# A change to a kernel

A Trainium2 kernel in raw Bass. Each change is traced through the code before it is run; then its result is given, and at the end why.

## The inputs

From the reference program:

~~~python
D_MODEL = 1024
BATCH = 1
SEQ = 256
DEPTH = 2
N_MIXERS = 2
HEAD_DIM = 64
N_Q_HEADS = D_MODEL // HEAD_DIM
N_KV_HEADS = N_Q_HEADS // 4
GQA_GROUP = N_Q_HEADS // N_KV_HEADS
WINDOW = 128
BLOCK = 128
REL_BUCKETS = 32
REL_MAX_DIST = 128
QKV_DIM = (N_Q_HEADS + 2 * N_KV_HEADS) * HEAD_DIM
CHUNK = 128
D_FFN_SG = 6 * D_MODEL
D_GATE = D_FFN_SG // 2
N_SG_GROUPS = 8
SG_GROUP_DIM = D_GATE // N_SG_GROUPS
N_KEYS = 128
N_EXPERTS = N_KEYS * N_KEYS
PEER_HEADS = 8
PEER_TOPK = 16
D_KEY = 256
D_HALF = D_KEY // 2
TOKEN_CHUNK = 128
NORM_EPS = 1e-6
LN_EPS = 1e-5
N_ATTN_LAYERS = (DEPTH + N_MIXERS - 1) // N_MIXERS
N_SG_LAYERS = DEPTH // N_MIXERS
kernel_name = "hybrid_swa_gmlp_peer_encoder"
_drawn_inputs = setup_inputs
def setup_inputs(seed: int = 0) -> dict:
    key = jax.random.key(seed)
    ks = jax.random.split(key, 20)
    nrm = jax.random.normal
    f32 = jnp.float32
    return {
        "x": nrm(ks[0], (BATCH, SEQ, D_MODEL), f32),
        "rel_table": 0.5 * nrm(ks[1], (REL_BUCKETS, N_Q_HEADS), f32),
        "mix_norm_g": 1.0 + 0.05 * nrm(ks[2], (DEPTH, D_MODEL), f32),
        "attn_w_in": nrm(ks[3], (N_ATTN_LAYERS, D_MODEL, QKV_DIM), f32) * D_MODEL ** -0.5,
        "attn_w_out": nrm(ks[4], (N_ATTN_LAYERS, N_Q_HEADS * HEAD_DIM, D_MODEL), f32) * (N_Q_HEADS * HEAD_DIM) ** -0.5,
        "attn_sink": 0.5 * nrm(ks[5], (N_ATTN_LAYERS, N_Q_HEADS), f32),
        "sg_w_in": nrm(ks[6], (N_SG_LAYERS, D_MODEL, D_FFN_SG), f32) * D_MODEL ** -0.5,
        "sg_ln_g": 1.0 + 0.05 * nrm(ks[7], (N_SG_LAYERS, D_GATE), f32),
        "sg_ln_b": 0.02 * nrm(ks[8], (N_SG_LAYERS, D_GATE), f32),
        "sg_w_spatial": nrm(ks[9], (N_SG_LAYERS, N_SG_GROUPS, CHUNK, CHUNK), f32) * CHUNK ** -0.5,
        "sg_b_spatial": 1.0 + 0.02 * nrm(ks[10], (N_SG_LAYERS, N_SG_GROUPS, CHUNK), f32),
        "sg_w_out": nrm(ks[11], (N_SG_LAYERS, D_GATE, D_MODEL), f32) * D_GATE ** -0.5,
        "ffn_norm_g": 1.0 + 0.05 * nrm(ks[12], (DEPTH, D_MODEL), f32),
        "peer_w_query": nrm(ks[13], (DEPTH, D_MODEL, PEER_HEADS * D_KEY), f32) * D_MODEL ** -0.5,
        "peer_sub_keys": nrm(ks[14], (DEPTH, PEER_HEADS, 2, N_KEYS, D_HALF), f32) * D_HALF ** -0.5,
        "peer_down": nrm(ks[15], (DEPTH, N_EXPERTS, D_MODEL), f32) * D_MODEL ** -0.5,
        "peer_up": nrm(ks[16], (DEPTH, N_EXPERTS, D_MODEL), f32) * PEER_HEADS ** -0.5,
        "final_norm_g": 1.0 + 0.05 * nrm(ks[17], (D_MODEL,), f32),
    }
def setup_inputs(seed=0):
    import zlib
    import numpy as np
    out = dict(_drawn_inputs(seed))
    spreads = {}
    factors = {}
    for name, (base, spread) in spreads.items():
        noise = np.random.default_rng([zlib.crc32(name.encode()), seed]).standard_normal(out[name].shape)
        drawn = base * np.exp(spread * noise) if base else spread * noise
        out[name] = __import__('jax').numpy.asarray(drawn.astype(out[name].dtype))
    for name, factor in factors.items():
        out[name] = (out[name] * factor).astype(out[name].dtype)
    return out
~~~

## The kernel

This version passes the check below. Parts that the changes do not touch are left out, as marked.

~~~python
from contextlib import ExitStack
import numpy as np
import concourse.bass as bass
from concourse import mybir
F32 = mybir.dt.float32
F32R = mybir.dt.float32r
BF16 = mybir.dt.bfloat16
U16 = mybir.dt.uint16
U32 = mybir.dt.uint32
ALU = mybir.AluOpType
ACT = mybir.ActivationFunctionType
AX = mybir.AxisListType
P = 128
D = 1024
T = 256
TT = T // P
KD = D // P
DEPTH = 2
HEADS, DH = 16, 64
PAIRS = HEADS // 2
# ... lines 21 to 23 left out
FT = FF // P
PH, TOPK, NK = 8, 16, 128
ITEMS = TT * PH
WIDE, NARROW = 4, 4
CAND = WIDE * TOPK + (TOPK - WIDE) * NARROW
HALF = NK // 2
SLOT = 7
# ... lines 31 to 37 stand in the diff
LOWEST = -3.0e38
GROUP = 4
RAW = 4
SPLIT = 4
AHEAD = 2
# ... lines 43 to 64 left out
def build(nc, x, attn_units, sg_units, query_units, down_units, up_units, sub_keys, rel_table, bucket_map, sink,
# ... lines 66 to 69 left out
    with ExitStack() as ctx:
        def sb(name, shape, dt=F32):
            return ctx.enter_context(nc.sbuf_tensor(name, shape, dt))
        def sem(name):
            return ctx.enter_context(nc.semaphore(name))
        x_hi = sb("x_hi", [P, KD, T], F32R)
        x_lo = sb("x_lo", [P, KD, T], F32R)
        raw = [sb(f"raw{s}", [P, D]) for s in range(RAW)]
        w_hi = [sb(f"w_hi{s}", [P, D], F32R) for s in range(SPLIT)]
        w_lo = [sb(f"w_lo{s}", [P, D], F32R) for s in range(SPLIT)]
        l_hi = [sb(f"l_hi{s}", [P, T], F32R) for s in range(GROUP)]
        l_lo = [sb(f"l_lo{s}", [P, T], F32R) for s in range(GROUP)]
        ident = sb("ident", [P, P])
# ... lines 83 to 90 left out
        gains = sb("gains", [P, 2 * DEPTH, KD])
        stat = sb("stat", [P, 8, 2])
# ... lines 93 to 97 left out
        HI = HALF * T
# ... lines 99 to 102 left out
        scaled = part(HI + 8192, TT * D).rearrange("p (t d) -> p t d", t=TT)
# ... lines 104 to 153 left out
            return product, same
        gain_row = part(HI + 10240, D)
        psum = ctx.enter_context(nc.psum_tensor("psum", [P, 8, 512], F32))
        y = [psum[:, 2 * t:2 * t + 2, :] for t in range(TT)]
# ... lines 158 to 163 stand in the diff
        used = sem("used")
        p1_read = sem("p1_read")
        l_hi_done = sem("l_hi_done")
        l_lo_done = sem("l_lo_done")
        x_landed = sem("x_landed")
        y_done = sem("y_done")
        h_done = sem("h_done")
# ... lines 171 to 175 left out
        gain_landed = sem("gain_landed")
        made = sem("made")
        ms_done = sem("ms_done")
        rstd_done = sem("rstd_done")
        scaled_done = sem("scaled_done")
        turned = sem("turned")
        xh_done = sem("xh_done")
        xl_done = sem("xl_done")
# ... lines 184 to 212 left out
        added = [[sem(f"added{n}_{t}") for t in range(TT)] for n in range(DEPTH)]
# ... lines 214 to 219 left out
        out_done = sem("out_done")
        out_stored = sem("out_stored")
        unit0, p10 = [], []
        at, pt = 0, 0
        for layer in range(DEPTH):
# ... lines 225 to 227 left out
            at = e["up"] + NK
# ... lines 229 to 233 left out
        l0 = [dict(mix=0, up=PAIRS), dict(mix=PAIRS + NK, up=PAIRS + NK + FT)]
        block = ctx.enter_context(nc.Block())
        @block.sync
        def _(sp):
            def load(n, source, i=0):
                if not (isinstance(i, int) and n < RAW):
                    sp.wait_ge(lo_done, i * GROUP + (n - RAW + 1))
                sp.dma_start(raw[n % RAW][:, :], source).then_inc(landed[n % RAW], 16)
            def stream(first, count, source):
# ... lines 243 to 248 left out
                with sp.Fori(start, passes) as i:
                    for c in range(GROUP):
                        load(first + c, source(i, c), i)
            def rows(a):
                return lambda i, c: a[bass.ds(i * GROUP + c, 1)].rearrange("o p n -> (o p) n")
            for t in range(TT):
                sp.dma_start(h[:, t, :], x[t * P:(t + 1) * P, :]).then_inc(x_landed, 16)
            sp.dma_start(table[0:BUCKETS, :], rel_table).then_inc(table_landed, 16)
            sp.dma_start(bucket_sb[0:BUCKETS + 1, :], bucket_map).then_inc(table_landed, 16)
            for layer in range(DEPTH):
                u = unit0[layer]
                stream(u["mix"], MIX_UNITS[layer], rows((attn_units, sg_units)[layer]))
                stream(u["query"], QUERY_UNITS, rows(query_units[layer]))
                stream(u["down"], NK, rows(down_units[layer]))
                def up_weights(c, i):
                    load(u["up"] + c, up_units[layer][:, bass.ds((i * GROUP + c) * D, D)], i)
                def up_gates(c, i):
                    sp.wait_ge(gated_up, i * GROUP + (layer * NK + c - G_TILES + 1))
                    sp.dma_start(g_t[c][:, :], gates[layer][bass.ds(i * GROUP + c, 1), :, :].rearrange("o p t -> (o p) t")
# ... lines 268 to 270 left out
                sp.wait_ge(added[layer][0], 16 * PH * TOPK)
                for c in range(GROUP):
                    sp.dma_start(g_t[c][:, 0:P], gates[layer][c, :, 0:P]).then_inc(g_landed[c], 16)
                sp.wait_ge(added[layer][1], 16 * PH * TOPK)
                for c in range(GROUP):
                    sp.dma_start(g_t[c][:, P:T], gates[layer][c, :, P:T]).then_inc(g_second[c], 16)
                with sp.Fori(1, NK // GROUP) as i:
# ... lines 278 to 287 stand in the diff
            pool.wait_ge(made, 1)
            pool.memset(neg_half[:, :], -0.5).then_inc(made, 1)
            pool.wait_ge(made, 2)
            pool.memset(table[BUCKETS:BUCKETS + 1, :], 1.0).then_inc(made, 1)
            pool.wait_ge(made, 3)
            pool.affine_select(out=ident[:, :], in_=ident[:, :], compare_op=ALU.not_equal, fill=1.0,
# ... lines 294 to 299 left out
            pool.dma_start(gains[:, :, :], mix_g).then_inc(const_landed, 16)
            pool.dma_start(sink_in, sink.partition_broadcast(P)).then_inc(const_landed, 16)
            n = [0]
            def root(t):
                n[0] += 1
                if n[0] > 1:
                    pool.wait_ge(rstd_done, n[0] - 1)
                pool.wait_ge(ms_done, n[0])
                pool.tensor_tensor(stat[:, 1, t], stat[:, 0, t], neg_half[:, t], ALU.pow).then_inc(rstd_done, 1)
            def roots():
                for t in range(TT):
                    root(slice(t, t + 1))
            def load_keys(layer):
                pool.dma_start(keys_t.rearrange("p n k -> p (n k)"), sub_keys[layer]).then_inc(keys_landed, 16)
            def clear(layer, chunks, at):
                for q in chunks:
                    pool.wait_ge(used, at(q))
# ... lines 317 to 338 left out
            pool.wait_ge(used, 8)
            load_keys(0)
            pool.wait_ge(made, 7)
            for layer in range(DEPTH):
                if layer == 0:
                    clear(0, range(NK // ZERO_UNITS), lambda q: 7 + 13 * q // 32)
                else:
                    roots()
                    at = unit0[1]["mix"]
# ... lines 348 to 351 left out
                pool.wait_ge(h_done, 4 * (2 * layer + 1))
                pool.dma_start(h_kept, h.rearrange("p t d -> p (t d)")).then_inc(h_stored, 16)
                scatter(layer)
                up = unit0[layer]["up"]
                if layer == 0:
                    at = up + HALF
                    for q in range(4):
                        c = slice(q * FF // 4, (q + 1) * FF // 4)
                        for where, what in ((g_bc[:, c], ln_g[c].partition_broadcast(P)),
# ... lines 361 to 363 left out
                            pool.wait_ge(used, at)
                            pool.dma_start(where, what).then_inc(sg_landed, 16)
                            at += 3
                    for q in range(4):
                        c = slice(q * FF // 4, (q + 1) * FF // 4)
                        pool.wait_ge(used, at)
                        pool.dma_start(bsp.rearrange("p j q -> p (j q)")[:, c], b_spatial[c].partition_broadcast(P)
                                       ).then_inc(sg_landed, 16)
                        at += 3
                    pool.wait_ge(used, up + KEYS_COLUMN + 16 * NK // T)
                    load_keys(1)
                for t in range(TT):
                    pool.wait_ge(used, up + H_COLUMN + (t + 1) * (D // T))
                    pool.dma_start(h[:, t, :], h_kept[:, t * D:(t + 1) * D]).then_inc(h_landed, 16)
                if layer:
                    pool.dma_start(gain_row, final_g.partition_broadcast(P)).then_inc(gain_landed, 16)
            roots()
        @block.scalar
        def _(act):
            def split_hi(n, i=0, group=GROUP):
                turns = group // RAW
                act.wait_ge(landed[n % RAW], i * (16 * turns) + 16 * (n // RAW + 1))
# ... lines 386 to 411 stand in the diff
            act.copy(bias_row_sb[0:HEADS, :], psum[0:HEADS, 0, :]).then_inc(bias_row_done, 1)
# ... lines 413 to 420 stand in the diff
                        split_hi(j + AHEAD)
                        act.wait_ge(used, j + 1)
                        act.copy(k_t[:, j, :], p1[0]).then_inc(p1_read, 1)
                    split_hi(2 + AHEAD)
                    split_hi(3 + AHEAD)
                    act.wait_ge(used, 4)
                    for t in range(TT):
                        act.copy(v_at[:, t, :], pg[t][:, 0:256]).then_inc(v_read, 1)
                    split_hi(4 + AHEAD)
                    def take_queries(j, unit, i=0):
                        act.wait_ge(used, i * GROUP + (unit + 1))
                        if j or not isinstance(i, int):
                            act.wait_ge(sc_done, i * 2 + j)
                        act.copy(q_back, p1[0].rearrange("p (b q) -> p b q", b=2)).then_inc(p1_read, 1)
# ... lines 435 to 440 left out
                    def take_turned(j, b, i=0):
                        act.wait_ge(pt_done, i * 4 + (2 * j + b + 1))
                        if not (j == 0 and isinstance(i, int)):
                            act.wait_ge(pv_done, i * 2 + j)
                        act.copy(prob_t[b][:, :, ::-1], psum[:, 5, :].rearrange("p (n q) -> p n q", n=4)
                                 ).then_inc(pt_read, 1)
                    take_queries(0, 4)
                    split_hi(5 + AHEAD)
# ... lines 449 to 451 left out
                    def pair(j, i=0):
# ... lines 453 to 466 left out
                        if uw:
                            act.wait_ge(used, i * GROUP + (uw + 1))
# ... lines 469 to 477 left out
                else:
                    with act.Fori(0, 3) as i:
                        for c in range(2):
                            for n in range(4):
                                split_hi(u["mix"] + 4 * c + n + AHEAD, i, 8)
                            act.wait_ge(used, i * 8 + (u["mix"] + 4 * c + 4))
                            for t in range(TT):
                                act.activation(v_sg[:, t, bass.ds(i * 1024 + 512 * c, 512)],
                                               psum[:, 2 * c + t, :], ACT.Gelu_apprx_tanh).then_inc(zv_read, 1)
                    m = u["mix"] + SG_V_UNITS
                    def tile(j, i=0):
                        first = j == 0 and isinstance(i, int)
                        un = m if first else m + 2 * j - 1
                        split_hi(un + AHEAD, i)
                        act.wait_ge(used, i * GROUP + (un + 1))
                        if not (first or (j == 1 and isinstance(i, int))):
                            act.wait_ge(gated_done, i * 2 + (j - 1))
                        act.activation(u_t[j % 2], p1[j % 2], ACT.Gelu_apprx_tanh).then_inc(p1_read, 1)
                        act.wait_ge(gated_done, i * 2 + (j + 1))
                        if not (first or (j == 1 and isinstance(i, int))):
                            act.wait_ge(used, i * GROUP + (m + 2 * j - 1))
                        act.copy(l_hi[j % 2][:, :], gated[j % 2]).then_inc(l_hi_done, 1)
                        if not first:
                            split_hi(m + 2 * j + AHEAD, i)
                    tile(0)
                    tile(1)
                    tile(2)
                    with act.Fori(0, (FT - 4) // 2) as i:
                        tile(3, i)
# ... lines 507 to 513 stand in the diff
                    act.activation(vals[:, item % 2, :], top1[:, item % 2, :], ACT.Exp, bias=least[:, item % 2:item % 2 + 1],
                                   accum_out=sums[:, item % 2:item % 2 + 1]).then_inc(exp_done, 1)
                def names(item):
                    t, head = item % TT, item // TT
                    act.wait_ge(found, ITEMS * layer + item + 1)
                    act.activation(ids2[:, :, :], chosen.rearrange("p (k o) -> p k o", o=1).broadcast_to([P, TOPK, 2]),
                                   ACT.Copy, scale=1.0 / T)
                    act.activation(ids[:, t, head, :], chosen, ACT.Copy, scale=1.0 / T)
                    act.activation(address[:, TOPK * item:TOPK * item + TOPK], chosen, ACT.Identity, bias=token[:, 0:1]
                                   ).then_inc(named, 1)
                for c in range(QUERY_UNITS):
                    split_hi(u["query"] + c + AHEAD)
                    act.wait_ge(used, u["query"] + c + 1)
                    act.copy(q_p[c % 2], p1[c % 2]).then_inc(p1_read, 1)
# ... lines 528 to 538 left out
                def evict(n, i=0, group=GROUP):
                    act.wait_ge(used, i * group + (u["down"] + n + 1))
                    act.activation(acts[:, bass.ds(i * group + n, 1), :], p1[n % 2].rearrange("p (o t) -> p o t", o=1),
# ... lines 542 to 552 left out
                def operand_hi(n, i=0):
                    act.wait_ge(gated_up, i * GROUP + (NK * layer + n + 1))
                    act.wait_ge(used, i * GROUP + (u["up"] + n - 3))
                    act.copy(l_hi[n % GROUP][:, :].rearrange("p (o t) -> p o t", o=1),
                             acts[:, bass.ds(i * GROUP + n, 1), :]).then_inc(l_hi_done, 1)
                for n in range(searched, NK):
# ... lines 559 to 561 left out
                    split_hi(u["down"] + n + AHEAD)
# ... lines 563 to 568 left out
                split_hi(u["up"] + 2)
                first_operand_hi(2)
                split_hi(u["up"] + 3)
# ... lines 572 to 575 left out
                split_hi(u["up"] + 4)
                operand_hi(4)
                split_hi(u["up"] + 5)
                with act.Fori(1, NK // GROUP - 1) as i:
# ... lines 580 to 591 stand in the diff
            def step(ins):
                own.inc(ins)
                dve.wait_ge(d, own.value())
            def split_lo(n, i=0, group=GROUP):
# ... lines 596 to 639 stand in the diff
                    step(dve.tensor_scalar(neg_sink, sink_in, -1.0, None, ALU.mult))
                norm_parts(2 * layer)
                if layer == 0:
                    for n in range(5):
                        split_lo(n + AHEAD)
                    dve.wait_ge(bias_landed, 16)
                    def scores_of(j, i=0):
                        own_pair = neg_sink[:, bass.ds(i * 4 + 2 * j, 2)]
                        dve.wait_ge(sc_done, i * 2 + (j + 1))
                        for b in range(2):
                            pr = prob[j % 2][b]
                            if not (j < 2 and isinstance(i, int)):
                                dve.wait_ge(pt_done, i * 4 + (2 * j - 3 + b))
                            step(dve.scalar_tensor_tensor(
                                out=pr, in0=psum[:, 6:8, T * b:T * b + T], scalar=DH ** -0.5,
                                in1=bias[:, bass.ds(i * 4 + 2 * j, 2), P * (1 - b):P * (1 - b) + T],
                                op0=ALU.mult, op1=ALU.add))
                            step(dve.tensor_reduce(sm[:, b, 0, :], pr, AX.X, ALU.max))
                            step(dve.scalar_tensor_tensor(out=sm[:, b, 1, :], in0=sm[:, b, 0, :], scalar=-1.0, in1=own_pair,
                                                          op0=ALU.mult, op1=ALU.min))
                            dve.tensor_tensor(sm[:, b, 3, :], sm[:, b, 1, :], own_pair, ALU.subtract).then_inc(nm_done, 1)
# ... lines 661 to 669 left out
                    def pair(j, i=0):
# ... lines 671 to 680 left out
                        dve.tensor_tensor(l_lo[0][:, :], pv, l_hi[0][:, :].bitcast(F32), ALU.subtract
                                          ).then_inc(l_lo_done, 1)
# ... lines 683 to 695 left out
                else:
# ... lines 697 to 707 left out
                    dve.tensor_scalar(stat[:, 0, :], stat[:, 3:5, 1], LN_EPS, None, ALU.add).then_inc(ms_done, 1)
                    dve.wait_ge(rstd_done, 7)
# ... lines 710 to 730 left out
                    def tile(j, i=0, last=False):
                        first = j == 0 and isinstance(i, int)
                        s = j % 2
                        un = m if first else m + 2 * j - 1
                        split_lo(un + AHEAD, i)
                        dve.wait_ge(mixed, i * 2 + (j + 1))
                        if not (j < 2 and isinstance(i, int)):
                            dve.wait_ge(l_hi_done, i * 2 + (l0[1]["mix"] + j - 1))
                        step(dve.tensor_tensor(gated[s].rearrange("p (c q) -> p c q", c=TT),
                                               pg[s][:, 0:T].rearrange("p (c q) -> p c q", c=TT),
                                               bsp[:, bass.ds(i * 2 + j, 1), :].broadcast_to([P, TT, P]), ALU.add))
                        dve.wait_ge(p1_read, i * 2 + (p["mix"] + j + 1))
                        dve.tensor_tensor(gated[s], gated[s], u_t[s], ALU.mult).then_inc(gated_done, 1)
                        if not last:
                            centred = centre_v(j + 1, i)
                        dve.wait_ge(l_hi_done, i * 2 + (l0[1]["mix"] + j + 1))
                        dve.tensor_tensor(l_lo[s][:, :], gated[s], l_hi[s][:, :].bitcast(F32), ALU.subtract
                                          ).then_inc(l_lo_done, 1)
                        if not last:
                            scale_v(j + 1, centred, i)
                        if not first:
                            split_lo(m + 2 * j + AHEAD, i)
# ... lines 753 to 756 left out
                    with dve.Fori(0, (FT - 4) // 2) as i:
                        own.loop(i, 6)
                        tile(3, i)
                        tile(4, i)
# ... lines 761 to 768 stand in the diff
                    return own.value()
                def after(m):
                    dve.wait_ge(d, m)
                    dve.sem_inc(passed, 1)
# ... lines 773 to 798 left out
                def candidates(item, m):
                    first, second = top2[:, item % 2, 0, :], top2[:, item % 2, 1, :]
# ... lines 801 to 1005 left out
                def gate(n, i=0):
                    dve.wait_ge(g_landed[n % G_TILES], i * 16 + 16 * (layer * NK // G_TILES + n // G_TILES + 1))
                    a = acts[:, bass.ds(i * GROUP + n, 1), :]
                    dve.tensor_tensor(a, a, g_t[n % G_TILES][:, :].rearrange("p (o t) -> p o t", o=1), ALU.mult
                                      ).then_inc(gated_up, 1)
                def operand_lo(n, i=0):
                    dve.wait_ge(l_hi_done, i * GROUP + (l0[layer]["up"] + n + 1))
                    dve.tensor_tensor(l_lo[n % GROUP][:, :].rearrange("p (o t) -> p o t", o=1), acts[:, bass.ds(i * GROUP + n, 1), :],
                                      l_hi[n % GROUP][:, :].bitcast(F32).rearrange("p (o t) -> p o t", o=1), ALU.subtract).then_inc(l_lo_done, 1)
                def first_gate(n):
                    dve.wait_ge(g_landed[n], 16 * (layer * NK // G_TILES + 1))
                    dve.tensor_tensor(acts[:, n, 0:P], acts[:, n, 0:P], g_t[n][:, 0:P], ALU.mult).then_inc(gated_first, 1)
# ... lines 1018 to 1021 left out
                def second_gate(n):
                    dve.wait_ge(g_second[n], 16 * (layer + 1))
                    dve.tensor_tensor(acts[:, n, P:T], acts[:, n, P:T], g_t[n][:, P:T], ALU.mult).then_inc(gated_up, 1)
                def second_operand_lo(n):
                    dve.wait_ge(l_hi_done, l0[layer]["up"] + n + 1)
                    dve.tensor_tensor(l_lo[n][:, P:T], acts[:, n, P:T], l_hi[n][:, P:T].bitcast(F32), ALU.subtract
                                      ).then_inc(l_lo_done, 1)
# ... lines 1029 to 1033 left out
                split_lo(u["up"] + 2)
                first_operand_lo(2)
                split_lo(u["up"] + 3)
# ... lines 1037 to 1042 left out
                gate(4)
                split_lo(u["up"] + 4)
                gate(5)
                operand_lo(4)
                split_lo(u["up"] + 5)
                with dve.Fori(1, NK // GROUP - 1) as i:
                    for c in range(GROUP):
# ... lines 1050 to 1069 stand in the diff
                pe.matmul(out_ap, hi_s, hi_m, start=start, stop=False)
                pe.matmul(out_ap, hi_s, lo_m, start=False, stop=False)
                return pe.matmul(out_ap, lo_s, hi_m, start=False, stop=stop)
            def transposed(n, bank, read, i=0, group=GROUP, norm=None):
                s = n % SPLIT
# ... lines 1075 to 1085 stand in the diff
                tok = slice(t * P, t * P + P)
                for b in range(2):
                    col = slice(512 * b, 512 * b + 512)
                    ins = three(psum[:, 2 * t + b, :], l_hi[s_l][:, tok], l_lo[s_l][:, tok], w_hi[s][:, col], w_lo[s][:, col],
                                first, last)
                    if last and 2 * t + b < 3:
                        ins.then_inc(y_done, 1)
                return ins
            def rows(n, s_l, operands, first, last, i=0, group=GROUP):
                pe.wait_ge(lo_done, i * group + (n + 1))
# ... lines 1096 to 1112 stand in the diff
                      ).then_inc(bias_row_pe, 1)
            for layer in range(DEPTH):
                u, p = unit0[layer], p10[layer]
                norm_turn(2 * layer)
                if layer == 0:
                    transposed(0, 0, None, norm=0)
                    transposed(1, 0, 1)
                    for n in (2, 3):
                        pe.wait_ge(lo_done, n + 1)
                        for kk in range(4):
                            k = 4 * (n - 2) + kk
                            c = slice(256 * kk, 256 * kk + 256)
                            for t in range(TT):
                                tok = slice(t * P, t * P + P)
                                ins = three(pg[t][:, 0:256], x_hi[:, k, tok], x_lo[:, k, tok], w_hi[n][:, c], w_lo[n][:, c],
                                            k == 0, k == KD - 1)
                        ins.then_inc(used, 1)
                    transposed(4, 0, 2)
                    pe.wait_ge(v_read, TT)
                    def scores_of(j, i=0):
                        pe.wait_ge(p1_read, i * 2 + (j + 3))
                        if not (j == 0 and isinstance(i, int)):
                            pe.wait_ge(nm_done, i * 4 + 2 * j)
                        for b in range(2):
                            for hd in range(2):
                                rows64 = slice(DH * hd, DH * hd + DH)
# ... lines 1139 to 1151 left out
                    def pair(j, i=0):
# ... lines 1153 to 1156 left out
                        if uq:
                            if not (j == 0 and isinstance(i, int)):
                                pe.wait_ge(l_lo_done, i * 2 + j)
                            transposed(uq, 0, i * 2 + (j + 4), i)
                        turn(j, 1, i)
                        if uw:
                            rows(uw, 0, i * 2 + j, j == 1, False, i)
                        if uq:
                            pe.wait_ge(p1_read, i * 2 + (j + 5))
                        elif j:
                            pe.wait_ge(l_lo_done, j)
# ... lines 1168 to 1184 left out
                    rows(19, 0, PAIRS, False, True)
                else:
                    def v_columns(i):
                        for c in range(2):
# ... lines 1189 to 1197 stand in the diff
                                        ins = three(psum[:, 2 * c + t, :], x_hi[:, k, tok], x_lo[:, k, tok],
                                                    w_hi[s][:, col], w_lo[s][:, col], k == 0, k == KD - 1)
                                ins.then_inc(used, 1)
                            if c == 0 and not isinstance(i, int):
                                pe.wait_ge(zv_read, i * 4)
                            if c == 1:
                                pe.wait_ge(zv_read, i * 4 + 2)
                    v_columns(0)
# ... lines 1206 to 1215 stand in the diff
                        for t in range(TT):
# ... lines 1217 to 1226 stand in the diff
                        tile(3, i)
                        tile(4, i)
                    tile(FT - 1)
                    rows(m + 2 * FT - 1, (FT - 1) % 2, l0[1]["mix"] + FT, False, True)
                norm_turn(2 * layer + 1)
                def against_keys(c, i):
                    pe.wait_ge(p1_read, i * GROUP + (p["query"] + c + 1))
                    if not (isinstance(i, int) and layer == 0 and c < 2):
# ... lines 1235 to 1239 left out
                def queries(i):
                    for c in range(GROUP):
                        transposed(u["query"] + c, c % 2, i * GROUP + (p["query"] + c - 1), i,
                                   norm=2 * layer + 1 if isinstance(i, int) and c == 0 else None)
                        if isinstance(i, int) and c == 1:
# ... lines 1245 to 1256 left out
                o0 = l0[layer]["up"]
                for c in range(GROUP):
                    pe.wait_ge(lo_done, u["up"] + c + 1)
                    pe.wait_ge(l_lo_first, GROUP * layer + c + 1)
                    tile_rows(u["up"] + c, c, 0, c == 0, False)
                for c in range(GROUP):
                    pe.wait_ge(l_lo_done, o0 + c + 1)
                    tile_rows(u["up"] + c, c, 1, c == 0, False).then_inc(used, 1)
                with pe.Fori(1, NK // GROUP - 1) as i:
# ... lines 1266 to 1272 stand in the diff
    n = np.abs(rel)
    nf = np.maximum(n, 1).astype(np.float32)
    ratio = np.log(nf / np.float32(exact)).astype(np.float32) / np.float32(np.log(MAX_DIST / exact))
    large = np.minimum(exact + (ratio * np.float32(half - exact)).astype(np.int32), half - 1)
# ... lines 1277 to 1282 left out
def columns(w):
    return w.reshape(KD, P, -1, P).transpose(2, 1, 0, 3).reshape(-1, P, D)
def kernel(x, rel_table, mix_norm_g, attn_w_in, attn_w_out, attn_sink, sg_w_in, sg_ln_g, sg_ln_b, sg_w_spatial,
# ... lines 1286 to 1288 left out
    order = [8 * (j % 2) + 4 * s + j // 2 for j in range(PAIRS) for s in range(2)]
    w_in, w_out = np.asarray(attn_w_in)[0], np.asarray(attn_w_out)[0]
    wq = columns(w_in[:, :HEADS * DH].reshape(D, HEADS, DH)[:, order].reshape(D, D))
    wk = columns(w_in[:, D:D + 256])
    wv = w_in[:, D + 256:].reshape(2, 4, P, 256).transpose(0, 2, 1, 3).reshape(2, P, D)
    wo = w_out.reshape(HEADS, DH, D)[order].reshape(PAIRS, P, D)
# ... lines 1295 to 1307 left out
    gains = np.stack([mix_g, ffn_g], 1).reshape(2 * DEPTH, KD, P).transpose(2, 0, 1)
    w_sp = np.asarray(sg_w_spatial)[0].transpose(2, 0, 1)
    arrays = dict(
# ... lines 1311 to 1317 left out
        gains=gains,
# ... lines 1319 to 1324 left out
    for layer in range(DEPTH):
# ... lines 1326 to 1341 left out
~~~

## The check

Each version is built for the chip and then run in the instruction-level simulator with its race detector on. The run must end, and the outputs must be finite and agree with the reference within bounds. A version can fail by a data race, a semaphore race, a deadlock, NaN or inf, wrong values, a read of memory that it has not written, or a refusal by the build. The simulator fills memory that was never written with NaN and refuses most reads of bytes that still belong to an earlier tile.

## Change 1, to the kernel above

~~~diff
--- before.py
+++ after.py
@@ -31,7 +31,8 @@
 SLOTS_FROM = 2
 FIRST_ITEMS = 3
 ZERO_UNITS = 4
-FILL = 26
+TURN_ORDER = (0, 4, 1, 5, 2, 6, 3, 7)
+FILL = 16
 G_TILES = 4
 RMS_EPS, LN_EPS = 1e-6, 1e-5
 MASKED = -1.0e30
@@ -158,6 +159,8 @@
         p1 = [psum[:, 4 + s, 0:T] for s in range(2)]
         pv = psum[:, 4, T:2 * T]
         pg = [psum[:, 6 + s, :] for s in range(2)]
+        def turn_at(t, k):
+            return psum[:, 4 + 2 * t + k // 4, P * (k % 4):P * (k % 4) + P]
         landed = [sem(f"landed{s}") for s in range(RAW)]
         hi_done = sem("hi_done")
         lo_done = sem("lo_done")
@@ -278,10 +281,11 @@
                     for c in range(GROUP):
                         up_weights(c, i)
                         up_gates(c, i)
-            for t in range(TT):
-                sp.wait_ge(out_done, t + 1)
-                sp.dma_start(out[t * P:(t + 1) * P, :], scaled[:, t, :]).then_inc(out_stored, 16)
-            sp.wait_ge(out_stored, 16 * TT)
+            for q in range(2 * TT):
+                t, cols = q // 2, slice(D // 2 * (q % 2), D // 2 * (q % 2) + D // 2)
+                sp.wait_ge(out_done, q + 1)
+                sp.dma_start(out[t * P:(t + 1) * P, cols], scaled[:, t, cols]).then_inc(out_stored, 16)
+            sp.wait_ge(out_stored, 16 * 2 * TT)
         @block.gpsimd
         def _(pool):
             pool.memset(ident[:, :], 0.0).then_inc(made, 1)
@@ -386,26 +390,30 @@
                 if not (isinstance(i, int) and n < SPLIT):
                     act.wait_ge(used, i * group + (n - SPLIT + 1))
                 act.copy(w_hi[n % SPLIT][:, :], raw[n % RAW][:, :]).then_inc(hi_done, 1)
-            def squares(z):
+            def squares_first(z):
                 if z == 0:
                     act.wait_ge(x_landed, 16 * TT)
                 else:
                     act.wait_ge(h_done, 4 * (z - 1) + 2)
                 act.activation(scaled[:, 0, :], h[:, 0, :], ACT.Square, scale=D ** -0.5, accum_out=stat[:, 2, 0:1]
                                ).then_inc(sq_done, 1)
+            def squares_second(z):
                 if z:
                     act.wait_ge(h_done, 4 * (z - 1) + 3)
                 act.activation(scaled[:, 1, 0:D // 2], h[:, 1, 0:D // 2], ACT.Square, scale=D ** -0.5,
                                accum_out=stat[:, 2, 1:2]).then_inc(sq_done, 1)
             def norm_parts(z):
-                for b in range(KD // 2):
-                    act.wait_ge(turned, 4 * z + b + 1)
-                    for k in (2 * b, 2 * b + 1):
-                        ins = act.activation(x_hi[:, k, :], psum[:, 4 + b, T * (k % 2):T * (k % 2) + T], ACT.Copy,
-                                             scale=gains[:, z, k:k + 1])
-                    ins.then_inc(xh_done, 1)
+                for t in range(TT):
+                    for at, k in enumerate(TURN_ORDER):
+                        if at < 2:
+                            act.wait_ge(turned, 4 * z + 2 * t + at + 1)
+                        else:
+                            act.wait_ge(xl_done, TT * KD * z + KD * t + at - 1)
+                        act.activation(x_hi[:, k, t * P:t * P + P], turn_at(t, k), ACT.Copy,
+                                       scale=gains[:, z, k:k + 1]).then_inc(xh_done, 1)
             act.preload_act_table(ACT.Exp)
-            squares(0)
+            squares_first(0)
+            squares_second(0)
             for n in range(AHEAD):
                 split_hi(n)
             act.wait_ge(bias_row_pe, 1)
@@ -413,8 +421,6 @@
             act.wait_ge(const_landed, 32)
             for layer in range(DEPTH):
                 u, p = unit0[layer], p10[layer]
-                if layer:
-                    squares(2 * layer)
                 norm_parts(2 * layer)
                 if layer == 0:
                     for j in range(2):
@@ -507,7 +513,8 @@
                         tile(4, i)
                     tile(FT - 1)
                     split_hi(m + 2 * FT - 1 + AHEAD)
-                squares(2 * layer + 1)
+                squares_first(2 * layer + 1)
+                squares_second(2 * layer + 1)
                 norm_parts(2 * layer + 1)
                 def exponentials(item):
                     act.wait_ge(shifted, ITEMS * layer + item + 1)
@@ -580,12 +587,17 @@
                     for c in range(GROUP):
                         split_hi(u["up"] + c + AHEAD, i)
                         operand_hi(c + 1, i)
-                for n in range(NK - GROUP, NK):
-                    if layer < DEPTH - 1 or n < NK - AHEAD:
-                        split_hi(u["up"] + n + AHEAD)
-                    if n < NK - 1:
-                        operand_hi(n + 1)
-            squares(2 * DEPTH)
+                split_hi(u["up"] + NK - 2)
+                operand_hi(NK - 3)
+                split_hi(u["up"] + NK - 1)
+                operand_hi(NK - 2)
+                operand_hi(NK - 1)
+                if layer < DEPTH - 1:
+                    split_hi(u["up"] + NK)
+                squares_first(2 * layer + 2)
+                if layer < DEPTH - 1:
+                    split_hi(u["up"] + NK + 1)
+                squares_second(2 * layer + 2)
         @block.vector
         def _(dve):
             own = Count(d)
@@ -596,44 +608,56 @@
                 dve.wait_ge(hi_done, i * group + (n + 1))
                 dve.tensor_tensor(w_lo[n % SPLIT][:, :], raw[n % RAW][:, :], w_hi[n % SPLIT][:, :].bitcast(F32),
                                   ALU.subtract).then_inc(lo_done, 1)
-            def norm(z, scale):
-                order = 2 * z + (1 if z > 2 else 0)
+            def halves(t):
+                return [(t, slice(D // 2 * b, D // 2 * b + D // 2)) for b in range(2)]
+            def norm_first(z):
                 dve.wait_ge(sq_done, 2 * z + 1)
                 dve.tensor_scalar(stat[:, 0, 0:1], stat[:, 2, 0:1], RMS_EPS, None, ALU.add).then_inc(ms_done, 1)
+            def norm_second(z):
                 step(dve.tensor_tensor_reduce(scaled[:, 1, D // 2:], h[:, 1, D // 2:], h[:, 1, D // 2:], 1.0 / D, 0.0,
                                               ALU.mult, ALU.add, stat[:, 6, 1:2]))
                 dve.wait_ge(sq_done, 2 * z + 2)
                 dve.scalar_tensor_tensor(out=stat[:, 0, 1:2], in0=stat[:, 2, 1:2], scalar=RMS_EPS, in1=stat[:, 6, 1:2],
                                          op0=ALU.add, op1=ALU.add).then_inc(ms_done, 1)
+            def rooted(z, t):
+                dve.wait_ge(rstd_done, 2 * z + (1 if z > 2 else 0) + t + 1)
+            def norm(z):
+                norm_first(z)
+                norm_second(z)
                 for t in range(TT):
-                    dve.wait_ge(rstd_done, order + t + 1)
-                    scale(t)
+                    rooted(z, t)
+                    to_scaled(t)
             def to_scaled(t):
-                dve.tensor_scalar(scaled[:, t, :], h[:, t, :], stat[:, 1, t:t + 1], None, ALU.mult
-                                  ).then_inc(scaled_done, 1)
+                for t, cols in halves(t):
+                    dve.tensor_scalar(scaled[:, t, cols], h[:, t, cols], stat[:, 1, t:t + 1], None, ALU.mult
+                                      ).then_inc(scaled_done, 1)
+            def to_out(t):
+                for t, cols in halves(t):
+                    dve.scalar_tensor_tensor(out=scaled[:, t, cols], in0=h[:, t, cols], scalar=stat[:, 1, t:t + 1],
+                                             in1=gain_row[:, cols], op0=ALU.mult, op1=ALU.mult).then_inc(out_done, 1)
             def norm_parts(z):
-                for b in range(KD // 2):
-                    dve.wait_ge(xh_done, 4 * z + b + 1)
-                    for k in (2 * b, 2 * b + 1):
-                        ins = dve.scalar_tensor_tensor(out=x_lo[:, k, :], in0=psum[:, 4 + b, T * (k % 2):T * (k % 2) + T],
-                                                       scalar=gains[:, z, k:k + 1], in1=x_hi[:, k, :].bitcast(F32),
-                                                       op0=ALU.mult, op1=ALU.subtract)
-                    ins.then_inc(xl_done, 1)
-            def residual(n, last_unit):
-                for q in range(4):
-                    t, cols = q // 2, slice(D // 2 * (q % 2), D // 2 * (q % 2) + D // 2)
+                for t in range(TT):
+                    for at, k in enumerate(TURN_ORDER):
+                        tok = slice(t * P, t * P + P)
+                        dve.wait_ge(xh_done, TT * KD * z + KD * t + at + 1)
+                        dve.scalar_tensor_tensor(out=x_lo[:, k, tok], in0=turn_at(t, k),
+                                                 scalar=gains[:, z, k:k + 1], in1=x_hi[:, k, tok].bitcast(F32),
+                                                 op0=ALU.mult, op1=ALU.subtract).then_inc(xl_done, 1)
+            def residual(n, t, last_unit):
+                for b, (t, cols) in enumerate(halves(t)):
+                    q = 2 * t + b
                     if q < 3:
                         dve.wait_ge(y_done, 3 * n + q + 1)
                     else:
                         dve.wait_ge(used, last_unit)
                     dve.tensor_tensor(h[:, t, cols], psum[:, q, :], h[:, t, cols], ALU.add).then_inc(h_done, 1)
-                dve.wait_ge(h_done, 4 * n + 4)
+                dve.wait_ge(h_done, 4 * n + 2 * t + 2)
             dve.wait_ge(x_landed, 16 * TT)
             dve.wait_ge(made, 7)
             for layer in range(DEPTH):
                 u, p = unit0[layer], p10[layer]
-                norm(2 * layer, to_scaled)
                 if layer == 0:
+                    norm(0)
                     for n in range(AHEAD):
                         split_lo(n)
                     dve.wait_ge(const_landed, 32)
@@ -761,8 +785,9 @@
                         own.end((FT - 4) // 2)
                     tile(FT - 1, 0, True)
                     split_lo(m + 2 * FT - 1 + AHEAD)
-                residual(2 * layer, u["query"])
-                norm(2 * layer + 1, to_scaled)
+                for t in range(TT):
+                    residual(2 * layer, t, u["query"])
+                norm(2 * layer + 1)
                 norm_parts(2 * layer + 1)
                 def mark(ins):
                     own.inc(ins)
@@ -1050,20 +1075,33 @@
                         gate(c + 2, i)
                         operand_lo(c + 1, i)
                         split_lo(u["up"] + c + AHEAD, i)
-                for n in range(NK - GROUP, NK):
-                    if n < NK - 2:
-                        gate(n + 2)
-                    if n < NK - 1:
-                        operand_lo(n + 1)
-                    if layer < DEPTH - 1 or n < NK - AHEAD:
-                        split_lo(u["up"] + n + AHEAD)
+                gate(NK - 2)
+                operand_lo(NK - 3)
+                split_lo(u["up"] + NK - 2)
+                gate(NK - 1)
+                operand_lo(NK - 2)
+                split_lo(u["up"] + NK - 1)
+                operand_lo(NK - 1)
                 dve.wait_ge(h_landed, 16 * TT * (layer + 1))
-                residual(2 * layer + 1, u["up"] + NK)
-            dve.wait_ge(gain_landed, 16)
-            def to_out(t):
-                dve.scalar_tensor_tensor(out=scaled[:, t, :], in0=h[:, t, :], scalar=stat[:, 1, t:t + 1], in1=gain_row,
-                                         op0=ALU.mult, op1=ALU.mult).then_inc(out_done, 1)
-            norm(2 * DEPTH, to_out)
+                z = 2 * layer + 2
+                residual(z - 1, 0, u["up"] + NK)
+                if layer < DEPTH - 1:
+                    split_lo(u["up"] + NK)
+                norm_first(z)
+                rooted(z, 0)
+                if layer < DEPTH - 1:
+                    to_scaled(0)
+                    split_lo(u["up"] + NK + 1)
+                else:
+                    dve.wait_ge(gain_landed, 16)
+                    to_out(0)
+                residual(z - 1, 1, u["up"] + NK)
+                norm_second(z)
+                rooted(z, 1)
+                if layer < DEPTH - 1:
+                    to_scaled(1)
+                else:
+                    to_out(1)
         @block.tensor
         def _(pe):
             def three(out_ap, hi_s, lo_s, hi_m, lo_m, start, stop):
@@ -1075,11 +1113,11 @@
                 pe.wait_ge(lo_done, i * group + (n + 1))
                 if read is not None:
                     pe.wait_ge(p1_read, read)
-                for k in range(KD):
+                for at, k in enumerate(TURN_ORDER):
                     if norm is not None:
-                        pe.wait_ge(xl_done, 4 * norm + k // 2 + 1)
+                        pe.wait_ge(xl_done, TT * KD * norm + KD + at + 1)
                     w = slice(k * P, k * P + P)
-                    ins = three(p1[bank], w_hi[s][:, w], w_lo[s][:, w], x_hi[:, k, :], x_lo[:, k, :], k == 0, k == KD - 1)
+                    ins = three(p1[bank], w_hi[s][:, w], w_lo[s][:, w], x_hi[:, k, :], x_lo[:, k, :], at == 0, at == KD - 1)
                 ins.then_inc(used, 1)
             def tile_rows(n, s_l, t, first, last):
                 s = n % SPLIT
@@ -1096,17 +1134,21 @@
                 pe.wait_ge(l_lo_done, operands)
                 tile_rows(n, s_l, 0, first, last)
                 tile_rows(n, s_l, 1, first, last).then_inc(used, 1)
+            def fill():
+                for k in range(FILL):
+                    pe.transpose(psum[:, 7, P * (k % 4):P * (k % 4) + P], x_lo[:, k % KD, P:T].bitcast(F32), ident[:, :])
             def norm_turn(z):
-                if z:
-                    for k in range(FILL):
-                        pe.transpose(psum[:, 7, P * (k % 4):P * (k % 4) + P], x_lo[:, k % KD, 0:P].bitcast(F32), ident[:, :])
+                if z % 2:
+                    fill()
                 for t in range(TT):
-                    pe.wait_ge(scaled_done, TT * z + t + 1)
                     for k in range(KD):
-                        at = T * (k % 2) + P * t
-                        ins = pe.transpose(psum[:, 4 + k // 2, at:at + P], scaled[:, t, k * P:(k + 1) * P], ident[:, :])
-                        if t == TT - 1 and k % 2:
+                        if k % 4 == 0:
+                            pe.wait_ge(scaled_done, 4 * z + 2 * t + k // 4 + 1)
+                        ins = pe.transpose(turn_at(t, k), scaled[:, t, k * P:(k + 1) * P], ident[:, :])
+                        if k % 4 == 3:
                             ins.then_inc(turned, 1)
+                    if z == 2 and t == 0:
+                        fill()
             pe.wait_ge(made, 4)
             pe.wait_ge(table_landed, 32)
             pe.matmul(psum[0:HEADS, 0, :], table[0:BUCKETS + 1, :], bucket_sb[0:BUCKETS + 1, :], start=True, stop=True
@@ -1189,9 +1231,9 @@
                             for n in range(4):
                                 s = (u["mix"] + 4 * c + n) % SPLIT
                                 pe.wait_ge(lo_done, i * 8 + (u["mix"] + 4 * c + n + 1))
-                                pe.wait_ge(xl_done, 4 * 2 + n + 1)
                                 for kk in range(2):
                                     k = 2 * n + kk
+                                    pe.wait_ge(xl_done, TT * KD * 2 + KD + TURN_ORDER.index(k) + 1)
                                     col = slice(512 * kk, 512 * kk + 512)
                                     for t in range(TT):
                                         tok = slice(t * P, t * P + P)
@@ -1206,10 +1248,7 @@
                     with pe.Fori(1, SG_V_UNITS // 8) as i:
                         v_columns(i)
                     m = u["mix"] + SG_V_UNITS
-                    def tile(j, i=0):
-                        first = j == 0 and isinstance(i, int)
-                        un = m if first else m + 2 * j - 1
-                        transposed(un, j % 2, (p["mix"] + j - 1) + i * 2, i)
+                    def mix(j, i=0):
                         pe.wait_ge(vn_done, i * 2 + (j + 1))
                         if not (j < 2 and isinstance(i, int)):
                             pe.wait_ge(gated_done, i * 2 + (j - 1))
@@ -1217,10 +1256,14 @@
                             ins = pe.matmul(pg[j % 2][:, t * P:t * P + P], v_norm[j % 2][:, t, :],
                                             wsp[:, bass.ds(i * 2 + j, 1), :].rearrange("p o q -> p (o q)"), start=True, stop=True)
                         ins.then_inc(mixed, 1)
-                        if not first:
-                            rows(m + 2 * j, (j - 1) % 2, i * 2 + (l0[1]["mix"] + j), j == 1, False, i)
+                    def tile(j, i=0):
+                        transposed(m + 2 * j - 1, j % 2, (p["mix"] + j - 1) + i * 2, i)
+                        if j == 1 and isinstance(i, int):
+                            mix(0)
+                        mix(j, i)
+                        rows(m + 2 * j, (j - 1) % 2, i * 2 + (l0[1]["mix"] + j), j == 1, False, i)
                     pe.wait_ge(sg_landed, 16 * SG_LOADS)
-                    tile(0)
+                    transposed(m, 0, p["mix"] - 1)
                     tile(1)
                     tile(2)
                     with pe.Fori(0, (FT - 4) // 2) as i:
@@ -1266,7 +1309,11 @@
                     for c in range(GROUP):
                         rows(u["up"] + c, c, i * GROUP + (o0 + c + 1), False, False, i)
                 for c in range(NK - GROUP, NK):
-                    rows(u["up"] + c, c % GROUP, o0 + c + 1, False, c == NK - 1)
+                    pe.wait_ge(lo_done, u["up"] + c + 1)
+                    pe.wait_ge(l_lo_done, o0 + c + 1)
+                    tile_rows(u["up"] + c, c % GROUP, 0, False, c == NK - 1)
+                for c in range(NK - GROUP, NK):
+                    tile_rows(u["up"] + c, c % GROUP, 1, False, c == NK - 1).then_inc(used, 1)
 def buckets():
     half, exact = BUCKETS // 2, BUCKETS // 4
     rel = np.arange(4 * P) - (2 * P - 1)
~~~

### Trace

1. The hunks, in order.
- Adds `TURN_ORDER`; `FILL` goes from 26 to 16.
- `turn_at(t, k)` is bank `4 + 2t + k//4`, columns `128*(k%4)`: t=0 uses banks 4 and 5, t=1 uses 6 and 7.
- SP stores four half-tiles on `out_done` 1..4; `out_stored` ends at 64.
- ACT `squares` is split; `norm_parts` makes 16 copies per norm, on `turned` and `xl_done`.
- ACT moves the squares of norms z=2 and z=4 to the layer tail and reorders it.
- DVE `norm` is split; `scaled_done` and `out_done` step 4 per norm, `xl_done` 16; `residual` runs per tile.
- DVE tail interleaves residual, norm and `split_lo`.
- PE `transposed` follows `TURN_ORDER`; `fill` writes bank 7 from `x_lo[:, k % KD, P:T]`.
- PE `v_columns` waits on `xl_done` per k; `mix(0)` moves into `tile(1)`.
- PE last four up units run all t=0 rows, then all t=1 rows.

2. Counts. `scaled_done`: PE waits `4z + 2t + k//4 + 1`, so 1..4 at z=0 and 13..16 at z=3, matching two increments per `to_scaled`. `turned` steps at k=3 and k=7, 4 per norm; ACT at=0 (k=0) waits `4z+2t+1`, at=1 (k=4) waits `4z+2t+2`. `rooted`: z=2 waits 5, 6; the layer norm takes 7 (`dve.wait_ge(rstd_done, 7)`); z=3 waits 8, 9; z=4 waits 10, 11. `out_done` reaches 4. All counts agree.

3. ACT and DVE in one bank. Copy `at` reads bank `4+2t+(at%2)`. For at≥2 ACT waits `xl_done` ≥ base+at−1, which means DVE op at−2, the last reader of that bank, is complete. DVE op `at` waits `xh_done` ≥ base+at+1, and ACT copy at+1 reads the other bank. At t=1, at=0 and 1 move to banks 6, 7 while DVE is still in 4, 5. The two engines never share a bank.

4. PE against these readers. While PE transposes t=1 into 6, 7, the readers sit in 4, 5. `transposed` with `norm` writes `p1[0]` in bank 4 after `xl_done` ≥ 16z+9, which covers all eight t=0 DVE reads, and each of those waited for its ACT copy. For k at position `at`, the count 16z+8+at+1 means both token halves of `x_lo[:, k]` exist. Writes to `pg` (banks 6, 7) at layer 0 follow `transposed(0)`, whose last wait is 16. In `v_columns`, k=7 has index 7 and waits 48, before any later `p1` or `pg` write. Closed by those waits.

5. Does `fill` at z=2 collide? It runs after the t=0 transposes, which waited `scaled_done` ≥ 10. It writes bank 7, which is idle: ACT and DVE are in 4, 5, and `residual` reads banks 0..3. It reads `x_lo[:, k, P:T]`, written by DVE for z=2 only after `xh_done` ≥ 41, which needs `turned` ≥ 11, incremented by a transpose issued after the fill. The Trainium skill, "TensorE: Matmul & The Clock Gate", states that matmuls start and end in program order, so the fill's reads are over. The earlier write (z=1) is covered by PE's wait on `xl_done` 32. At odd z the fill precedes all transposes, at the place it had before, and the same chain through `turned` orders its reads. At z=0 there is no fill, so nothing unwritten is read.

6. Can the PE tail deadlock? U = `u["up"]`. The first loop needs `lo_done` ≥ U+128 and `l_lo_done` ≥ o0+128 while `used` stands at U+124. ACT `split_hi(U+127)` waits `used` ≥ U+124, met. `operand_hi(127)` waits `used` ≥ U+124 and `gated_up` ≥ 128·layer+128, given by `gate(NK - 1)`, which DVE issues after `split_lo(U+126)`. `gate(127)` needs `g_landed`, whose DMA waits `gated_up` for tile 123. SP's `load(U+127)` waits `lo_done` ≥ U+124. All are reachable without `used` passing U+124. `split_hi(U+128)` waits `used` ≥ U+125, given by the first unit of the second loop; it overwrites `w_hi[0]` only after both tiles of unit U+124 are done. `split_hi(U+129)` waits U+126. No cycle here.

7. The tail across engines. DVE: `residual(z-1, 0)` waits `y_done` 3n+1, 3n+2, given at the end of the first PE loop; it reads banks 0, 1 while PE writes 2, 3. `h_done` reaches 4n+2 = 4(z−1)+2, releasing `squares_first`. `split_lo(U+128)` needs `hi_done` U+129, which ACT issues before `squares_first`. `norm_first`, then Pool `root` gives `rstd_done` 5. In layer 0 Pool passes the `h` reload waits on `used` ≥ `up + H_COLUMN + (t+1)*4`; DVE already waited `h_landed` for those, so Pool is at `roots()`. `split_lo(U+129)` needs ACT's next `split_hi`, which precedes `squares_second`; that waits `h_done` 4(z−1)+3, given by `residual(z-1, 1)` after it on DVE. The order is consistent.

8. Does `scaled` race? ACT `squares_first` writes `scaled[:, 0, :]` and increments `sq_done`; DVE waits on it before `to_scaled(0)`. `squares_second` writes `scaled[:, 1, 0:512]`; DVE's reduce writes `scaled[:, 1, 512:]` under `step`, then waits `sq_done` 2z+2 before `to_scaled(1)`. PE reads tile 0 meanwhile, disjoint bytes. The reduce reads `h[:, 1, 512:]` after `dve.wait_ge(h_done, 4 * n + 2 * t + 2)` = 4n+4. `to_scaled(0)` reads `h[:, 0]` after the wait for 4n+2. `stat` columns 0 and 1 are separate elements, each behind `ms_done` or `rstd_done`. The t=0 transposes at z=2 write banks 4, 5, last read by `evict` before `l_lo_done`, which PE waited on.

9. Is `gain_row` read earlier than its load? `dve.wait_ge(gain_landed, 16)` precedes `to_out(0)`, and Pool issues the DMA before the final `roots()`. The output DMAs of tile 0 read `scaled[:, 0]` while later writes touch other bytes.

10. Moving `mix(0)`. PE order: `transposed(m, 0)`, `transposed(m+1, 1)`, `mix(0)`, `mix(1)`, `rows(m+2)`. `transposed(m+1)` waits `lo_done` ≥ m+2 and `p1_read` ≥ `p["mix"]`, a count older than ACT's `tile(0)`. Unit m+1 is split AHEAD=2 units earlier, in the `v_columns` stage (ACT's last is mix+24+1 = m+1), before DVE's `tile(0)` waits on `mixed`. `mix(1)` waits `vn_done` 2, from `scale_v(1)` in DVE's `tile(0)`, which needs `mixed` 1, `p1_read` and `l_hi_done` of tile 0, all independent of `mix(1)`. `used` still counts m, m+1, m+2 in order. The DVE lines before `tile(0)` are left out. Inside `Fori` j is 3 or 4, so `mix(0)` is issued once.

11. Semaphore ambiguity and legality. Each changed semaphore has one incrementing engine. `out_stored` is waited only at its full total of 64. `xh_done` and `xl_done` reach 64 over four norms. A fp32 transpose output of 128 columns lies inside one bank; accumulation starts at `at == 0` and stops at `at == 7`, covering all eight k once. Gains use the same k as the `x_hi` slice. ACT and DVE each read one PSUM tensor. The removed `squares(2 * layer)` and `norm(2 * layer)` reappear with their waits as z = 2·layer+2, with `sq_done` and `ms_done` in the same order.

12. Weighing. No cycle, miscount or unordered access was found. The riskiest new access is the fill's read of `x_lo[:, k, P:T]` at z=2 beside DVE's rewriting of `x_lo`, closed by `act.wait_ge(turned, 4 * z + 2 * t + at + 1)` and `dve.wait_ge(xh_done, ...)`. Next is the shared reading of banks 4..7, closed by `act.wait_ge(xl_done, TT * KD * z + KD * t + at - 1)`. Residual risk lies in a race or deadlock through lines left out. The forecast is a pass.

Verdict before the run: it passes the check (chance of passing: 80 in 100).

### Result

The version passed the check.

## Why change 1 passed

A near version failed with a data race:

~~~text
PsumBankConflict: PSUM bank conflict (core 0): DVE READ(psum) and the earlier Activation READ(psum) both use PSUM bank 4, partitions 0-31, and nothing orders them: the earlier instruction is Activation instruction #9 and engine DVE is only synchronized with Activation instructions through #6.
Prior Instruction I-2418 : ACT Activation out=[dt.float32r@x_hi_set+768:[[2048, 128], [1, 128]]] in=[dt.float32@psum_set+2432:[[4096, 128], [1, 128]], 0, dt.float32@gains_set+3:[[32, 128], [1, 1]], 0] func=ActivationFunctionType.Copy  update:S[xh_done]++1
[cut]
~~~

From that version to this one (the hunks that bear on the fault; 2 others are left out):

~~~diff
--- before.py
+++ after.py
@@ -32,4 +32,5 @@
 FIRST_ITEMS = 3
 ZERO_UNITS = 4
+TURN_ORDER = (0, 4, 1, 5, 2, 6, 3, 7)
 FILL = 16
 G_TILES = 4
@@ -404,7 +405,9 @@
             def norm_parts(z):
                 for t in range(TT):
-                    for k in range(KD):
-                        if k % 4 == 0:
-                            act.wait_ge(turned, 4 * z + 2 * t + k // 4 + 1)
+                    for at, k in enumerate(TURN_ORDER):
+                        if at < 2:
+                            act.wait_ge(turned, 4 * z + 2 * t + at + 1)
+                        else:
+                            act.wait_ge(xl_done, TT * KD * z + KD * t + at - 1)
                         act.activation(x_hi[:, k, t * P:t * P + P], turn_at(t, k), ACT.Copy,
                                        scale=gains[:, z, k:k + 1]).then_inc(xh_done, 1)
@@ -635,12 +638,10 @@
             def norm_parts(z):
                 for t in range(TT):
-                    for k in range(KD):
+                    for at, k in enumerate(TURN_ORDER):
                         tok = slice(t * P, t * P + P)
-                        dve.wait_ge(xh_done, TT * KD * z + KD * t + k + 1)
-                        ins = dve.scalar_tensor_tensor(out=x_lo[:, k, tok], in0=turn_at(t, k),
-                                                       scalar=gains[:, z, k:k + 1], in1=x_hi[:, k, tok].bitcast(F32),
-                                                       op0=ALU.mult, op1=ALU.subtract)
-                        if t == TT - 1:
-                            ins.then_inc(xl_done, 1)
+                        dve.wait_ge(xh_done, TT * KD * z + KD * t + at + 1)
+                        dve.scalar_tensor_tensor(out=x_lo[:, k, tok], in0=turn_at(t, k),
+                                                 scalar=gains[:, z, k:k + 1], in1=x_hi[:, k, tok].bitcast(F32),
+                                                 op0=ALU.mult, op1=ALU.subtract).then_inc(xl_done, 1)
             def residual(n, t, last_unit):
                 for b, (t, cols) in enumerate(halves(t)):
~~~

The weakest place is `norm_parts`, where ACT and DVE both read the transposed tiles. `turn_at(t, k)` puts four values of k in one bank. The Trainium skill, "PSUM — Partial Sum Buffer", states that two engines in one bank and quadrant collide, reads against reads included, at any columns; the message applies the same rule.

In the near version both engines walked `for k in range(KD)`, and DVE waited only `xh_done` for its own k. DVE could read k=0 in bank 4 while ACT went on through k=1, 2, 3 in that bank. The message shows it: the ACT copy reads `psum_set+2432`, which is 4·512 + 384, so bank 4, k=3, with `gains_set+3`. It is instruction #9, and DVE is synchronized only through #6, three earlier, likely the copy of k=0.

This version closes it with two parts that need each other. `TURN_ORDER = (0, 4, 1, 5, 2, 6, 3, 7)` alternates banks, so the copy beside DVE op `at` lies in the other bank. `act.wait_ge(xl_done, TT * KD * z + KD * t + at - 1)` holds copy `at` until DVE op at−2, the previous reader of its bank, is complete; this needs `xl_done` incremented by every DVE op, where the near version counted only `t == TT - 1`. The pass is a simulator run; the chip was not run.

The trace in hindsight. Step 3 decided it: banks alternating by `at`, and the `xl_done` wait for op at−2. Step 12 ranked this access second, behind the fill; the near version failed exactly here. Steps resting on left-out lines include 6 (the semaphore after the gate DMA, `unit0`), 7 (`H_COLUMN`), 8 (which ACT read last used banks 4, 5), 10 (where unit m+1 is split on DVE, `vn_done` from `scale_v`). Step 5 cited matmul program order for `pe.transpose` in `fill`. The run settles the doubt about a race or deadlock through left-out lines, for the simulator only.

To carry over. When a change packs several PSUM slices into one bank and has ACT and DVE both read them in a per-slice pipeline, compute the bank of each step and check that the leading engine cannot enter a bank the trailing engine is still reading. A forward wait per slice is not enough; the leading engine's next read in the same bank and quadrant has to be ordered after the trailing engine's read, here by a wait back from the trailing engine, unless the trailing engine waits for the leading engine's last read of the bank, as the version before the change did.
